# A change to a kernel

A Trainium2 kernel in raw Bass. Each change is traced through the code before it is run; then its result is given, and at the end why.

## The inputs

From the reference program:

~~~python
D_MODEL = 1024
BATCH = 1
SEQ = 256
DEPTH = 4
HEAD_DIM = 64
ROT_DIM = HEAD_DIM // 4
ROPE_THETA = 500000.0
N_MIXERS = 3
A_HEADS = D_MODEL // HEAD_DIM
A_KV_HEADS = 4
A_WINDOW = 128
WIN_BLK = 128
B_HEADS = D_MODEL // HEAD_DIM
B_GROUPS = ((128, 1), (512, 4), (2048, 16))
C_HEADS = D_MODEL // HEAD_DIM
MOBA_BLOCK = 256
MOBA_TOPK = 3
MOBA_QCHUNK = 16
D_FF = ((8 * D_MODEL + 3 * 256 - 1) // (3 * 256)) * 256
DN_ALPHA = (2 * DEPTH) ** 0.25
DN_BETA = (8 * DEPTH) ** -0.25
LN_EPS = 1e-5
NEG = -1e30
DEPTH_2 = 2
MEM_TOKENS = 256
N_BRANCH = 4
BRANCH_DIM = 512
CONV_DIM = 512
CONV_WIDTH = 3
DSA_HEADS = 8
DSA_HEAD_DIM = 64
IDX_HEADS = 8
IDX_DIM = 64
TOPK_MAX = 256
Q_BLOCK = 128
HG_HEADS = 4
HG_DK = 128
HG_DV = 128
HG_CHUNK = 64
MEM_HEADS = 4
MEM_HEAD_DIM = 128
ROT_DIM_2 = DSA_HEAD_DIM // 4
FFN_DIM = ((8 * D_MODEL // 3 + 255) // 256) * 256
EPS = 1e-6
IN_COLS = sum(SPLIT_SIZES)
_drawn_inputs = setup_inputs
def setup_inputs(seed=0):
    out = dict(first_inputs(seed))
    for name, value in second_inputs(seed + 1).items():
        if name != "x":
            out[name + "_2"] = value
    return out
def setup_inputs(seed=0):
    import zlib
    import numpy as np
    out = dict(_drawn_inputs(seed))
    spreads = {}
    factors = {'a_b_qkv': 2.876,
     'a_sinks': 5.562,
     'dsa_q_norm_2': 8.0,
     'dsa_k_norm_2': 8.0,
     'hgrn_lower_bounds_2': 4.111,
     'hgrn_out_norm_2': 5.581,
     'mem_norm_2': 8.0,
     'mem_q_norm_2': 8.0,
     'mem_k_norm_2': 8.0,
     'norm_ffn_2': 2.752}
    for name, (base, spread) in spreads.items():
        noise = np.random.default_rng([zlib.crc32(name.encode()), seed]).standard_normal(out[name].shape)
        drawn = base * np.exp(spread * noise) if base else spread * noise
        out[name] = __import__('jax').numpy.asarray(drawn.astype(out[name].dtype))
    for name, factor in factors.items():
        out[name] = (out[name] * factor).astype(out[name].dtype)
    return out
~~~

## The kernel

This version passes the check below. Parts that the changes do not touch are left out, as marked.

~~~python
from contextlib import ExitStack
import concourse.bass as bass
from concourse import mybir
import numpy as np
F32 = mybir.dt.float32
F32R = mybir.dt.float32r
I32 = mybir.dt.int32
ALU = mybir.AluOpType
ACT = mybir.ActivationFunctionType
AX = mybir.AxisListType
P = 128
SEQ, D = 256, 1024
T = SEQ // P
KC = D // P
NW = 512
# ... lines 16 to 18 left out
SLOTS = 3
HD, ROT = 64, 16
HALF = ROT // 2
THETA = 500000.0
DEPTH, DEPTH2 = 4, 2
ALPHA = (2 * DEPTH) ** 0.25
NEG = -1e30
TAKEN = -3e38
# ... lines 27 to 38 left out
PI_IN = 3.1415925
N_FIRST, N_LATE = 3, DEPTH2 * 9
SMALL = 64 + 64 + 64 + 8
class Steps:
    def __init__(self, eng, sem):
        self.eng, self.sem, self.n = eng, sem, 0
    def did(self, ins):
        ins.then_inc(self.sem, 1)
        self.n += 1
    def settle(self, but=0):
        self.eng.wait_ge(self.sem, self.n - but)
def build(nc, x_in, positions, ln_g, ln_b, a_w_qkv, a_b_qkv, a_sinks, a_w_o, a_b_o, b_w_qkv, b_w_o, c_w_qkv, c_w_o,
# ... lines 51 to 53 left out
    with ctx:
        def sb(name, shape, dt=F32):
            return ctx.enter_context(nc.sbuf_tensor(name, shape, dt))
        def sem(name):
            return ctx.enter_context(nc.semaphore(name))
# ... lines 59 to 74 left out
        sm = sb("sm", [P, 3, 768])
        pts = sb("pts", [P, 2, 768])
# ... lines 77 to 93 left out
        sk8 = sb("sk8", [P, 2, 16])
# ... lines 95 to 103 left out
        abo = arena[:, 5120:6144]
# ... lines 105 to 120 left out
        HSTATE = [blk(0)[:, 0:512], blk(0)[:, 512:1024], blk(2)[:, 0:512]]
# ... lines 122 to 127 left out
        banks = {n: ctx.enter_context(nc.psum_tensor(f"bank_{n}", [P, 512], F32))
                 for n in ("L0", "L1", "S0", "S1", "T0", "T1", "O0", "O1")}
        LB, SB, TB, OB = (["L0", "L1"], ["S0", "S1"], ["T0", "T1"], ["O0", "O1"])
        QB = SB + LB
        ACC = [["S0", "S1"], ["O0", "O1"]]
        raw_full = [[sem(f"raw_full{q}_{h}") for h in range(2)] for q in range(SLOTS)]
        hi_done, lo_done = sem("hi_done"), sem("lo_done")
        lin_done = sem("lin_done")
        aev, dev = sem("act_evacuated"), sem("dve_evacuated")
        draw_full = [sem("draw_full0"), sem("draw_full1")]
        dhi_done, dlo_done = sem("dhi_done"), sem("dlo_done")
        down_done = sem("down_done")
        sum_done = sem("sum_done")
        silu_done, h_done = sem("silu_done"), sem("hidden_done")
        tp_done = sem("transposed")
        thi_done, tlo_done = sem("thi_done"), sem("tlo_done")
        turn_done = sem("turn_done")
        rope_done = sem("rope_done")
# ... lines 146 to 152 stand in the diff
        in_full, out_full = sem("in_full"), sem("out_full")
        loaded, late_loaded = sem("loaded"), sem("late_loaded")
        gb_full, rows_full = sem("gb_full"), sem("rows_full")
        const_done = sem("const_done")
        trig = sem("trig")
        rel_done, rel_used = sem("rel_done"), sem("rel_used")
        sel_done = sem("sel_done")
        conv_done = sem("conv_done")
        hg_act, hg_dve, hg_pe = sem("hg_act"), sem("hg_dve"), sem("hg_pe")
        dve_step, act_step, pool_step = sem("dve_step"), sem("act_step"), sem("pool_step")
        stages = []
# ... lines 164 to 170 stand in the diff
            return st
        def load_gains(rows, after):
            add("gains", rows=rows, after=after)
            n["gb"] += len(rows)
        def split(src, ready, dst, nkc=KC, inside=False):
            st = add("split", src=src, ready=ready, dst=dst, nkc=nkc)
            st["deferred"] = inside
            n["tp"] += nkc // 2
            n["sg"] += nkc // 2
            return (tlo_done, [[st["at"]["sg"] + k // 2 + 1 for k in range(nkc)]] * T, dst)
        second, last_ffn = [None], [None]
        def finishes(w, t, last):
            n["lin"] += 1
# ... lines 184 to 190 stand in the diff
            second[0] = None
            if lhs:
                for half in range(2):
                    chunks.append(([(0, cols(weights, half * NW, (half + 1) * NW))], KC, NW))
                for t in range(T):
                    for half in range(2):
                        finishes(n["w"] + half, t, t == T - 1)
                n["w"] += 2
            else:
                last_ffn[0]["then"] = st
            n["dev"] += 2 * T
            n["stat"] += T
            n["xr"] += T
            n["tp"] += 2 * T
            n["sg"] += 2 * T
            second[0] = st
            return (tlo_done, [[st["at"]["sg"] + 2 * t + k // 4 + 1 for k in range(KC)] for t in range(T)], (xt_hi, xt_lo))
        def linear(lhs, loads, ncols, evac, nkc=KC, turned=False, func=ACT.Copy, narrow=None, after=(),
                   into=LB, mid=None, inside=None, **kw):
# ... lines 210 to 220 left out
        def pair(lhs, loads, evac, kws):
            st = add("pair", lhs=lhs, second=second[0], evac=evac, w=n["w"],
                     two=[dict(evac=evac, w=n["w"] + q, ncols=NW, turned=False, narrow=None, func=ACT.Copy, **kw)
# ... lines 224 to 239 left out
        def turn(src, ready, dst, nb_=4):
# ... lines 241 to 245 left out
            add("rope", buf=buf, nh=nh, table=table, after=after)
            n["rope"] += 1
            return (rope_done, n["rope"])
        def headnorm(buf, nh, hd, gain, after, gate=None):
            add("headnorm", buf=buf, nh=nh, hd=hd, gain=gain, after=after, gate=gate)
# ... lines 251 to 257 stand in the diff
                st["deferred"] = True
            for st in fill:
                st["kind"] = "fill"
            bank0 = 0
            for u in units:
                u["bank0"] = bank0
                u["seg0"], u["ttr0"], u["p0"], u["tp0"], u["pt0"] = n["seg"], n["ttr"], n["p"], n["tp"], n["pt"]
                u["pieces"], off, bank, used = [], 0, 0, 0
                for row, (pieces, _, _) in enumerate(u["rows"]):
                    for mask, products in pieces:
                        width = sum(c for _, _, c in products)
                        if used + width > NW:
                            bank, used = bank + 1, 0
                        u["pieces"].append((row, off, width, bank, used, mask, products))
                        off, used = off + width, used + width
                u["cols"], u["banks"] = off, bank + 1
                per_bank = 3 * P if off > NW else NW
                u["turns"] = [(c, min(c + per_bank, off)) for c in range(0, off, per_bank)]
                bank0 += u["banks"]
                n["seg"] += u["banks"]
# ... lines 278 to 284 stand in the diff
            st = add("ffn", lhs=lhs, second=second[0], w=n["w"], d=n["d"], wu=w_up, wd=w_dn, alpha=alpha,
                     evacuate=evacuate, index=n["ffn"], mem=mem, then=None, mem_split=None)
            second[0], last_ffn[0] = None, st
            n["ffn"] += 1
            for j in range(FJ):
# ... lines 290 to 327 left out
        lhs = split(x, x_is, (xt_hi, xt_lo))
        for i in range(DEPTH):
            kind, j = i % 3, i // 3
            if kind == 0:
# ... lines 332 to 343 left out
                is_in = pair(lhs, [a_cols(2), a_cols(0)], "bias",
                             [dict(tk=tks[0], c=2, v=vv, inn=n["inn"]), dict(tk=tks[1], c=0, v=vv, inn=n["inn"])])
                if i == 0:
                    add("masks")
                k_ok = rope(heads(tks[0]), 8, 0, is_in[0])
                pair_end()
# ... lines 350 to 355 stand in the diff
                turn(tks[1], q_ok, qT[:, 0:4])
                first = (turn_done, n["turn"])
                behind = [turn(tk, ok, qT[:, 4:8])]
                units = []
                for h in range(16):
                    kv, rows = h // 4, []
                    for t in range(T):
                        m, nk = causal(1, t)
# ... lines 364 to 368 left out
                o_is = attention(units, HD ** -0.5, [(turn_done, n["turn"]), (dev, n["dev"])], first, behind, in_twos=True)
                wo, bias = a_w_o[j], True
            elif kind == 1:
# ... lines 372 to 374 left out
                def b_cols(which, g, half):
                    c0 = (g * 3 + which) * D + half * NW
                    return [(0, cols(b_w_qkv[j], c0, c0 + NW))]
                for half in range(2):
# ... lines 379 to 388 left out
                    for which, g in todo:
# ... lines 390 to 393 left out
                        st = linear(lhs, b_cols(which, g, half), NW, "act", dst=dst, after=after)
                        done = (aev, n["aev"])
                        if which < 2:
                            ok = rope(dst.rearrange("p t (h d) -> p t h d", d=HD), 8, 0, done)
                        for f in pend:
# ... lines 399 to 407 stand in the diff
                                [(masks[:, 2:4, :], prod[0:2]), (masks[:, 4, :], prod[2:3])]
# ... lines 409 to 415 stand in the diff
                kT = blk(2, 2048).rearrange("p (h s) -> p h s", s=SEQ)
                vv = blk(4, 2048).rearrange("p (t c) -> p t c", t=T)
                def c_cols(c):
                    return [(0, cols(c_w_qkv[j], c * NW, (c + 1) * NW))]
# ... lines 420 to 426 left out
                for c in range(2, 6):
                    which, half = c // 2, c % 2
# ... lines 429 to 438 left out
                units = []
                for h in range(16):
                    rows = []
                    for t in range(T):
                        m, nk = causal(0, t)
                        rows.append(([(m, [(head_ap(qT, h, t * P, t * P + P), head_ap(kT, h, 0, nk), nk)])],
                                     [vv[:, s, h * HD:h * HD + HD] for s in range(nk // P)],
                                     r[:, t, h * HD:h * HD + HD]))
                    units.append(dict(rows=rows, dv=HD, sink=None))
                o_is = attention(units, HD ** -0.5, [(aev, n["aev"])], (turn_done, n["turn"]), [st], in_twos=True)
                wo, bias = c_w_o[j], False
            load_gains([ln_g[i, 0], ln_b[i, 0]], [o_is, (x_ready, n["xr"])])
# ... lines 451 to 457 stand in the diff
                ffn(lhs, w_gate_up[i], w_down[i], ALPHA)
                lhs = renorm("layer", r, ALPHA)
                x_is = (x_ready, n["xr"])
            else:
                m = mem_rows(0, [x_is])
                m_is = (x_ready, n["xr"])
# ... lines 464 to 468 left out
        for l in range(DEPTH2):
# ... lines 470 to 480 left out
            sel = smflat[:, 1536:2048].rearrange("p (t c) -> p t c", t=T)
# ... lines 482 to 528 left out
            units = []
# ... lines 530 to 534 left out
            o_is = attention(units, 128 ** -0.5, [], (turn_done, n["turn"]), [], fill=[st], ps=ps2, rounds=6)
# ... lines 536 to 547 left out
            fill = [linear(lhs, w_cols(c0), NW, "act", turned=True, dst=blk(b_).rearrange("p (h s) -> p h s", s=SEQ), after=[])
# ... lines 549 to 623 left out
        full, count = [], [0] * SLOTS
        for w, (loads, _, _) in enumerate(chunks):
# ... lines 626 to 785 left out
        def _(act):
# ... lines 787 to 803 left out
            def rows_hi(st, t):
                for g in range(2):
                    q = st["at"]["tp"] + 2 * t + g
                    act.wait_ge(tp_done, q + 1)
                    act.activation(xt_hi[:, 4 * g:4 * g + 4, t * P:(t + 1) * P],
                                   banks[TB[q % 2]][:, :].rearrange("p (k s) -> p k s", s=P), ACT.Copy).then_inc(thi_done, 1)
            def group_hi(st, g):
                hi, q = st["dst"][0], st["at"]["tp"] + g
                act.wait_ge(tp_done, q + 1)
                act.activation(hi[:, 2 * g:2 * g + 2, :], banks[TB[q % 2]][:, :].rearrange("p (k s) -> p k s", s=SEQ),
                               ACT.Copy).then_inc(thi_done, 1)
            def evacuated(st, t, bank):
                act.wait_ge(lin_done, lin_at[st["w"], t])
                ps = banks[bank]
                if st["turned"]:
                    act.activation(st["dst"][:, 2 * t:2 * t + 2, :], ps[:, :].rearrange("p (h s) -> p h s", s=SEQ),
                                   st["func"]).then_inc(aev, 1)
                elif st["narrow"]:
# ... lines 822 to 825 left out
                    act.activation(iwb[:, t, :], ps[:, 192:200], ACT.Copy, scale=8 ** -0.5).then_inc(aev, 1)
                else:
                    act.activation(st["dst"][:, t, :], ps[:, 0:st["ncols"]], st["func"]).then_inc(aev, 1)
# ... lines 829 to 832 left out
            for st in stages:
# ... lines 834 to 842 left out
                elif st["kind"] == "bound_logs":
# ... lines 844 to 848 left out
                    act.activation(lbp[:, 5, :], lbp[:, 4, :], ACT.Ln, bias=1.0).then_inc(trig, 1)
# ... lines 850 to 890 left out
                elif st["kind"] == "turn":
                    for t in range(T):
                        act.wait_ge(tp_done, at["tp"] + t + 1)
                        act.activation(st["dst"][:, 0:st["nb"], t * P:t * P + P],
                                       banks[TB[(at["tp"] + t) % 2]][:, 0:st["nb"] * P].rearrange("p (h s) -> p h s", s=P),
                                       ACT.Copy).then_inc(turn_done, 1)
                elif st["kind"] == "attention":
                    U = st["units"]
                    def exps(i):
                        u, k = U[i], at["unit"] + i
                        act.wait_ge(nb_done, k + 1)
                        if u["sink"]:
                            j, h = u["sink"]
                            step.did(act.activation(es[:, k % 4, 0:len(u["rows"])], nb[:, k % 4, 0:len(u["rows"])], ACT.Exp,
                                                    bias=sinks[:, j, h:h + 1]))
                        for row in range(len(u["rows"])):
                            mine = [q for q in u["pieces"] if q[0] == row]
                            q = slice(mine[0][1], mine[-1][1] + mine[-1][2])
# ... lines 909 to 914 stand in the diff
                        act.wait_ge(pv_done, k + 1)
                        for row, (_, _, o) in enumerate(u["rows"]):
                            ins = act.activation(o, banks[OB[k % 2]][:, row * u["dv"]:(row + 1) * u["dv"]], ACT.Copy,
                                                 scale=rl[:, k % 4, row:row + 1])
                        ins.then_inc(o_done, 1)
                    steps = len(U) + 3
                    for late in st["fill"]:
                        after(late)
# ... lines 923 to 928 stand in the diff
                            split_hi(*split_at(st["fill"], i, steps))
                        for late, t in ends(st["fill"], i - 1, steps):
                            evacuated(late, t, LB[t])
                    for late, t in ends(st["fill"], steps - 1, steps):
                        evacuated(late, t, LB[t])
                elif st["kind"] == "ffn":
                    w0, d0 = st["w"], st["d"]
                    then, mem_split = st["then"], st["mem_split"]
                    def hi_down(j):
# ... lines 938 to 941 left out
                        for k in range(2):
                            act.activation(dhi[d % 2, k][:, :], draw[:, d % 2, k, :], ACT.Copy).then_inc(dhi_done, 1)
# ... lines 944 to 947 left out
                    def hidden_hi(j, t=None):
                        q = at["tp"] + j + (t == 1)
                        ts = slice(0, SEQ) if t is None else slice(t * P, (t + 1) * P)
                        act.wait_ge(tp_done, q + 1)
# ... lines 952 to 985 left out
                elif st["kind"] == "select":
# ... lines 987 to 989 left out
                    for e in range(4 * T):
                        t, k = e // 4, at["rel"] + e
                        nk = P * (t + 1)
                        act.wait_ge(s_done, at["seg"] + e + 1)
                        if k >= 2:
                            act.wait_ge(rel_used, k - 1)
                        act.activation(relu2[:, k % 2, :, 0:nk],
                                       banks[SB[(at["seg"] + e) % 2]][:, :].rearrange("p (h s) -> p h s", s=SEQ)[:, :, 0:nk],
                                       ACT.Relu, scale=HD ** -0.5).then_inc(rel_done, 1)
# ... lines 999 to 1001 left out
                elif st["kind"] == "decay_logs":
                    ha, hd_, hp = st["counts"]
                    act.wait_ge(aev, st["aev_z"])
# ... lines 1005 to 1008 left out
                    act.activation(blk(2), blk(2), ACT.Ln, bias=1.0).then_inc(hg_act, 1)
                elif st["kind"] == "decay_sums":
                    ha, hd_, hp = st["counts"]
                    if st["l"] > 0:
# ... lines 1013 to 1017 left out
                        act.activation(blk(7), blk(7), ACT.Ln, bias=1.0).then_inc(hg_act, 1)
# ... lines 1019 to 1029 left out
                elif st["kind"] == "hgrn":
                    ha, hd_, hp = st["counts"]
                    late = st["fill"]
                    for t in range(T):
                        act.wait_ge(tp_done, at["tp"] + t + 1)
# ... lines 1035 to 1040 left out
                    for t in range(T):
                        act.wait_ge(hg_pe, hp + T + 3 + t + 1)
                        act.activation(hyc[:, t, :], banks[OB[t]][:, :], ACT.Copy).then_inc(hg_act, 1)
        @block.vector
        def _(dve):
            step = Steps(dve, dve_step)
            splitting = [0]
            def split_lo(w, halves=(0, 1)):
                if w >= WIDE:
                    return
                _, nkc, ncols = chunks[w]
# ... lines 1052 to 1067 left out
            def group_lo(st, g):
                hi, lo = st["dst"]
                dve.wait_ge(thi_done, st["at"]["sg"] + g + 1)
                dve.tensor_tensor(lo[:, 2 * g:2 * g + 2, :],
                                  banks[TB[(st["at"]["tp"] + g) % 2]][:, :].rearrange("p (k s) -> p k s", s=SEQ),
                                  hi[:, 2 * g:2 * g + 2, :].bitcast(F32), ALU.subtract).then_inc(tlo_done, 1)
            def add_residual(st, t, h):
                dst, cs = st["dst"], slice(h * NW, (h + 1) * NW)
                if st["lhs"]:
                    dve.wait_ge(lin_done, lin_at[st["w"] + h, t])
# ... lines 1078 to 1089 stand in the diff
                    dve.wait_ge(dev, st["at"]["dev"] + 2 * t + h + 1)
                    step.did(dve.bn_stats(bns[:, t, h, :], st["dst"][:, t, h * NW:(h + 1) * NW]))
            def statistics(st, t):
                if st["norm"] == "layer":
                    step.settle()
# ... lines 1095 to 1097 left out
                    dve.tensor_tensor_reduce(out=smflat[:, 0:D], in0=st["dst"][:, t, :], in1=st["dst"][:, t, :], scale=1.0,
                                             scalar=0.0, op0=ALU.mult, op1=ALU.add,
                                             accum_out=vst[:, t:t + 1]).then_inc(var_done, 1)
# ... lines 1101 to 1104 left out
                    step.did(dve.scalar_tensor_tensor(out=x[:, t, :], in0=st["dst"][:, t, :], scalar=mv[:, t, 0:1],
                                                      in1=gb[:, 0, :], op0=ALU.subtract, op1=ALU.mult))
# ... lines 1107 to 1115 left out
                    dve.scalar_tensor_tensor(out=r[:, t, :], in0=st["dst"][:, t, :], scalar=rs[:, t:t + 1],
                                             in1=gb[:, 0, :], op0=ALU.mult, op1=ALU.mult).then_inc(x_ready, 1)
# ... lines 1118 to 1130 left out
            def biased(st, t, bank):
                dve.wait_ge(rows_full, 16 * st["inn"])
                dve.wait_ge(lin_done, lin_at[st["w"], t])
                ps, c0 = banks[bank], st["c"] * NW
                if st["c"] < 2:
                    dve.tensor_tensor(st["tk"][:, t, :], ps[:, :], abias[:, c0:c0 + NW], ALU.add).then_inc(dev, 1)
# ... lines 1137 to 1141 left out
                dve.tensor_tensor(st["v"][:, t, :], ps[:, 256:512], abias[:, c0 + 256:c0 + 512], ALU.add).then_inc(dev, 1)
# ... lines 1143 to 1151 left out
            def lifted(w, t, half, bank, held, first=False):
                gate, gate_is = held
                h0 = half * NW
                dve.wait_ge(aev, gate_is)
                dve.wait_ge(lin_done, lin_at[w, t])
                if first:
                    dve.tensor_tensor(r[:, t, h0:h0 + NW], gate[:, t, :], banks[bank][:, :], ALU.mult).then_inc(dev, 1)
# ... lines 1159 to 1162 left out
            for st in stages:
                at = st["at"]
                if st["kind"] == "setup":
# ... lines 1166 to 1199 left out
                    for dst, a in ((rope_s, r_), (rope_c, c_)):
                        ins = dve.tensor_scalar(dst[:, :, :, :].rearrange("p b t c -> p (b t c)"), a, PI_IN, -PI_IN,
# ... lines 1202 to 1204 left out
                    ins.then_inc(trig, 1)
# ... lines 1206 to 1253 left out
                elif st["kind"] == "pair":
                    a, b = st["two"]
                    split_upto(st["w"] + 1)
                    if st["evac"] == "bias":
                        biased(a, 0, LB[0])
                    if st["second"]:
                        rows_lo(st["second"], 1)
                    if st["evac"] == "bias":
                        biased(b, 0, LB[1])
# ... lines 1263 to 1268 stand in the diff
                elif st["kind"] == "renorm":
                    w = st["w"]
                    if st["lhs"]:
                        split_upto(w + 1)
                        if st["second"]:
# ... lines 1274 to 1300 left out
                elif st["kind"] == "rope":
# ... lines 1302 to 1306 left out
                    cs, sn = (f[:, st["table"]].unsqueeze(2).to_broadcast([P, T, nh, HALF]) for f in (rope_c, rope_s))
# ... lines 1308 to 1313 left out
                elif st["kind"] == "dup":
                    dve.wait_ge(rope_done, at["rope"])
                    dve.tensor_copy(st["buf"][:, :, :, HD:2 * HD], st["buf"][:, :, :, 0:HD]).then_inc(rope_done, 1)
                elif st["kind"] == "headnorm":
                    nh, hd = st["nh"], st["hd"]
                    dve.wait_ge(*st["after"])
                    dve.wait_ge(x_ready, at["xr"])
# ... lines 1321 to 1338 left out
                elif st["kind"] == "norms":
                    count = at["stat"]
                    if st["layer"]:
# ... lines 1342 to 1348 left out
                        for t in range(T):
                            dve.wait_ge(var_done, count + t + 1)
# ... lines 1351 to 1353 left out
                        for t in range(T):
                            dve.wait_ge(rstd_done, count + t + 1)
# ... lines 1356 to 1360 left out
                    if at["xr"]:
                        dve.wait_ge(x_ready, at["xr"])
# ... lines 1363 to 1365 left out
                    for t in range(T):
                        dve.wait_ge(rstd_done, count + t + 1)
                        dve.scalar_tensor_tensor(out=r[:, t, :], in0=x[:, t, :], scalar=rs[:, t:t + 1], in1=mix_gain,
                                                 op0=ALU.mult, op1=ALU.mult).then_inc(x_ready, 1)
                elif st["kind"] == "attention":
                    U = st["units"]
                    if at["sel"]:
                        dve.wait_ge(sel_done, at["sel"])
# ... lines 1374 to 1396 stand in the diff
                    def copies(i):
                        u, k = U[i], at["unit"] + i
# ... lines 1399 to 1404 stand in the diff
                    def reciprocal(i):
                        u, k = U[i], at["unit"] + i
                        count = len(u["rows"])
                        dve.wait_ge(p_done, k + 1)
                        if u["sink"]:
                            step.did(dve.tensor_tensor(ls[:, k % 4, 0:count], ls[:, k % 4, 0:count], es[:, k % 4, 0:count],
                                                       ALU.add))
                            step.settle()
                        dve.reciprocal(rl[:, k % 4, 0:count], ls[:, k % 4, 0:count]).then_inc(rl_done, 1)
# ... lines 1414 to 1424 left out
                elif st["kind"] == "ffn":
# ... lines 1426 to 1448 left out
                            dve.scalar_tensor_tensor(out=x[:, t, q], in0=x[:, t, q], scalar=st["alpha"],
                                                     in1=banks[ACC[t][h]][:, :], op0=ALU.mult, op1=ALU.add).then_inc(dev, 1)
# ... lines 1451 to 1465 left out
                    for j in range(2, FJ - 1):
# ... lines 1467 to 1472 left out
                        if st["mem"] and j == 4:
                            dve.wait_ge(rows_full, 16 * st["mem"]["inn"])
# ... lines 1475 to 1630 left out
                        step.did(dve.tensor_scalar(st["sel"][:, t, 0:P * (t + 1)], score[t][:, left, :], TAKEN / 2, NEG,
                                                   ALU.is_gt, ALU.mult))
                    for t in range(T):
                        step.settle(1 - t)
                        dve.tensor_tensor(st["sel"][:, t, 0:P * (t + 1)], st["sel"][:, t, 0:P * (t + 1)], causal(0, t)[0],
                                          ALU.add).then_inc(sel_done, 1)
        @block.tensor
        def _(pe):
            held = {}
            def take(bank):
                if bank in held:
                    pe.wait_ge(*held.pop(bank))
# ... lines 1643 to 1694 left out
            def three(bank, lhs, w, t, ks, first=False, rows=False):
                ready, values, (xh, xl) = lhs
                wh, wl = wide(whi, w, KC, NW), wide(wlo, w, KC, NW)
                for k in ks:
                    if rows and k % 2 == 0:
                        pe.wait_ge(ready, values[t][k + 1])
                    if first and k in (0, KC // 2):
                        pe.wait_ge(lo_done, 2 * w + 1 + (k > 0))
                    for q, (xx, ww) in enumerate(((xh, wh), (xl, wh), (xh, wl))):
                        mm = pe.matmul(banks[bank][:, :], xx[:, k, t * P:(t + 1) * P], ww[:, k, :],
                                       start=(k == 0 and q == 0), stop=(k == KC - 1 and q == 2))
                if ks[-1] == KC - 1:
                    mm.then_inc(lin_done, 1)
            def turn_group(st, g):
                pe.wait_ge(*st["ready"])
                name = TB[(st["at"]["tp"] + g) % 2]
                take(name)
                for k in range(2):
                    for t in range(T):
                        c0, o0 = (2 * g + k) * P, k * SEQ + t * P
                        mm = pe.transpose(banks[name][:, o0:o0 + P], st["src"][:, t, c0:c0 + P], ident[:, :])
                mm.then_inc(tp_done, 1)
                held[name] = (tlo_done, st["at"]["sg"] + g + 1)
            ALL, LATE = list(range(KC)), 6
            for st in stages:
# ... lines 1720 to 1740 left out
                elif st["kind"] == "lifts":
                    w = st["w"]
                    ready, values, (xh, xl) = st["lhs"]
                    for t in range(T):
                        for h in range(2):
# ... lines 1746 to 1748 left out
                            for k in range(4):
                                if t == 0 and k % 2 == 0:
                                    pe.wait_ge(ready, values[0][k + 1])
                                    pe.wait_ge(lo_done, 2 * (w + h) + 1 + k // 2)
                                for q, (xx, ww) in enumerate(((xh, wh), (xl, wh), (xh, wl))):
                                    mm = pe.matmul(banks[name][:, :], xx[:, k, t * P:(t + 1) * P], ww[:, k, :],
                                                   start=(k == 0 and q == 0), stop=(k == 3 and q == 2))
                            mm.then_inc(lin_done, 1)
# ... lines 1757 to 1782 left out
                elif st["kind"] == "attention":
                    U = st["units"]
                    pe.wait_ge(*st["first"])
                    def scores(i):
                        u, was = U[i], -1
                        for q, (row, off, width, bank, b0, m, products) in enumerate(u["pieces"]):
# ... lines 1789 to 1791 left out
                            for qq, kk, nk in products:
                                mm = pe.matmul(banks[name][:, b0:b0 + nk], qq, kk, start=True, stop=True)
                                b0 += nk
                            was = bank
                            if q + 1 == len(u["pieces"]) or u["pieces"][q + 1][3] != bank:
# ... lines 1797 to 1812 stand in the diff
                        for q, (c0, c1) in enumerate(u["turns"]):
                            name = TB[(u["tp0"] + q) % 2]
                            take(name)
# ... lines 1816 to 1827 stand in the diff
                                mm = pe.matmul(banks[name][:, row * u["dv"]:(row + 1) * u["dv"]],
                                               pts[:, k % 2, c * P:(c + 1) * P], v, start=(q == 0), stop=(q == len(vs) - 1))
                                c += 1
                        mm.then_inc(pv_done, 1)
                        held[name] = (o_done, k + 1)
# ... lines 1833 to 1848 left out
                elif st["kind"] == "ffn":
                    w0, d0, sg0, tp0, h0 = st["w"], st["d"], at["sg"], at["tp"], at["h"]
# ... lines 1851 to 1858 left out
                    def turned_hidden(j, t=None):
                        q = j + (t == 1)
                        name = TB[(tp0 + q) % 2]
                        pe.wait_ge(h_done, h0 + 1 + max(turn_of(j, t_) for t_ in ((0, 1) if t is None else (t,))))
                        take(name)
                        for k in range(2):
                            for t_ in ((0, 1) if t is None else (t,)):
                                o0 = k * SEQ + t_ * P if t is None else k * P
                                mm = pe.transpose(banks[name][:, o0:o0 + P], hid[:, j % 2, t_, k * P:(k + 1) * P], ident[:, :])
                        mm.then_inc(tp_done, 1)
                        held[name] = (tlo_done, sg0 + q + 1)
                    def down(j, t, ks=(0, 1)):
# ... lines 1871 to 1875 left out
                        for k in ks:
                            pe.wait_ge(dlo_done, 2 * d + k + 1)
                            for h in range(2):
                                n_ = slice(h * NW, (h + 1) * NW)
                                for q, (yy, ww) in enumerate(((yt_hi, dhi[d % 2, k][:, n_]), (yt_lo, dhi[d % 2, k][:, n_]),
                                                              (yt_hi, dlo[:, d % 2, k, n_]))):
                                    mm = pe.matmul(banks[ACC[t][h]][:, :], yy[:, 2 * b + k, t * P:(t + 1) * P], ww,
                                                   start=(j == 0 and k == 0 and q == 0),
                                                   stop=(j == FJ - 1 and k == 1 and q == 2))
                        if t == 1 and ks[-1] == 1:
                            mm.then_inc(down_done, 1)
                        elif j == FJ - 1 and t == 0:
                            mm.then_inc(sum_done, 1)
# ... lines 1889 to 2015 left out
~~~

## The check

Each version is built for the chip and then run in the instruction-level simulator with its race detector on. The run must end, and the outputs must be finite and agree with the reference within bounds. A version can fail by a data race, a semaphore race, a deadlock, NaN or inf, wrong values, a read of memory that it has not written, or a refusal by the build. The simulator fills memory that was never written with NaN and refuses most reads of bytes that still belong to an earlier tile. The race detector takes semaphore waits and drains, with what follows from them, as order. Queue order serves between TensorE's matmuls and transposes, except in the row-tile case below; on another engine it does not order a compute instruction's write after an earlier compute instruction's read, whatever the distance. It also counts as data races, when nothing orders them, two engines on one PSUM bank and 32-partition quadrant, reads included; two matmuls from different row tiles of one tiling mode into one bank and quadrant; and two Pool instructions in which different Q7 cores both read or both write the same 16 partitions, the cores being counted from each operand's start partition. A wait on an engine's compute instruction covers its earlier compute instructions. Most reads of SBUF or PSUM bytes last written under another tensor's name are refused, padding included.

## Change 1, to the kernel above

~~~diff
--- before.py
+++ after.py
@@ -146,7 +146,7 @@
         s_done = sem("s_done")
         ttr_done, nb_done = sem("ttr_done"), sem("nb_done")
         p_done = sem("p_done")
-        pt_done, rl_done = sem("pt_done"), sem("rl_done")
+        pt_done, pt_act_done, rl_done = sem("pt_done"), sem("pt_act_done"), sem("rl_done")
         pv_done, o_done = sem("pv_done"), sem("o_done")
         var_done, rstd_done = sem("var_done"), sem("rstd_done")
         x_ready = sem("x_ready")
@@ -164,7 +164,7 @@
         chunks = []
         lin_at, fin = {}, {}
         n = dict(lin=0, w=0, d=0, aev=0, dev=0, tp=0, sg=0, turn=0, rope=0, seg=0, unit=0, stat=0, ffn=0, gb=0,
-                 xr=0, h=0, ttr=0, p=0, pt=0, rel=0, conv=0, hga=0, hgd=0, hgp=0, sel=0, inn=0)
+                 xr=0, h=0, ttr=0, p=0, pt=0, pta=0, rel=0, conv=0, hga=0, hgd=0, hgp=0, sel=0, inn=0)
         def add(kind, **kw):
             st = dict(kind=kind, at=dict(n), deferred=False, **kw)
             stages.append(st)
@@ -184,7 +184,7 @@
             lin_at[w, t] = n["lin"]
             if last:
                 fin[w] = n["lin"]
-        def renorm(norm, dst, alpha, lhs=None, weights=None, bias=None):
+        def renorm(norm, dst, alpha, lhs=None, weights=None, bias=False):
             st = add("renorm", norm=norm, dst=dst, alpha=alpha, lhs=lhs, bias=bias, w=n["w"], gbv=n["gb"],
                      rows=x if norm == "layer" else r, second=second[0] if lhs else None,
                      when=[(x_ready, n["xr"] + t + 1) for t in range(T)])
@@ -251,7 +251,7 @@
             n["stat"] += 1
             n["rope"] += 1
             return (rope_done, n["rope"])
-        def attention(units, scale, ready, first, behind, lead=2, in_twos=False, fill=(), ps=sm, rounds=0):
+        def attention(units, scale, ready, first, behind, lead=2, in_twos=False, fill=(), ps=sm, rounds=0, shared=False):
             add("attention", units=units, scale=scale, ready=ready, first=first, behind=behind, lead=lead, in_twos=in_twos,
                 fill=fill, ps=ps, qb=SB if fill else QB, rounds=rounds)
             for st in behind:
@@ -278,7 +278,9 @@
                 n["ttr"] += len(u["pieces"])
                 n["p"] += 1
                 n["tp"] += len(u["turns"])
-                n["pt"] += len(u["turns"])
+                u["pta0"], u["by_act"] = n["pta"], [shared and q > 0 for q in range(len(u["turns"]))]
+                n["pta"] += sum(u["by_act"])
+                n["pt"] += len(u["turns"]) - sum(u["by_act"])
             n["unit"] += len(units)
             return (o_done, n["unit"])
         def ffn(lhs, w_up, w_dn, alpha, evacuate=False, mem=None):
@@ -350,6 +352,7 @@
                 q_ok = rope(heads(tks[1]), 8, 0, is_in[1])
                 turn(tks[0], k_ok, kT)
                 add("exp_table")
+                add("biased_rows", inn=n["inn"])
                 tk = next_tok()
                 linear(lhs, a_cols(1), NW, "bias", tk=tk, c=1, v=vv, inn=n["inn"])
                 ok = rope(heads(tk), 8, 0, (dev, n["dev"]))
@@ -399,9 +402,9 @@
                             turn(*f)
                         pend = [(dst, ok, (qT, kT)[which][g])] if which < 2 else []
                     units = []
-                    for h in range(8):
-                        hh = half * 8 + h
-                        for t in range(T):
+                    for pair_ in range(4):
+                        for t, h in [(t, h) for t in range(T) for h in (2 * pair_, 2 * pair_ + 1)]:
+                            hh = half * 8 + h
                             k0, nk = (P, P) if t == 0 else (0, SEQ)
                             prod = [(head_ap(qT[g], h, t * P, t * P + P), head_ap(kT[g], h, 0, nk), nk) for g in range(3)]
                             pieces = [(masks[:, 2:5, P:SEQ], prod)] if t == 0 else \
@@ -409,7 +412,7 @@
                             rows = [(pieces, [vv[g][:, s, h * HD:h * HD + HD] for g in range(3) for s in range(nk // P)],
                                      r[:, t, hh * HD:hh * HD + HD])]
                             units.append(dict(rows=rows, dv=HD, sink=None))
-                    o_is = attention(units, HD ** -0.5, [(aev, n["aev"])], (turn_done, n["turn"]), [st], lead=1)
+                    o_is = attention(units, HD ** -0.5, [(aev, n["aev"])], (turn_done, n["turn"]), [st], lead=1, in_twos=True, shared=True)
                 wo, bias = b_w_o[j], False
             else:
                 qT = blk(0, 2048).rearrange("p (h s) -> p h s", s=SEQ)
@@ -451,7 +454,7 @@
             lhs = split(r, o_is, (xt_hi, xt_lo))
             if i == 1:
                 add("bound_logs")
-            lhs = renorm("layer", r, ALPHA, lhs, wo, abo if bias else None)
+            lhs = renorm("layer", r, ALPHA, lhs, wo, bias)
             x_is = (x_ready, n["xr"])
             load_gains([ln_g[i, 1], ln_b[i, 1]], [x_is])
             if i < DEPTH - 1:
@@ -909,6 +912,15 @@
                             ins = act.activation(st["ps"][:, k % 3, q], st["ps"][:, k % 3, q], ACT.Exp, bias=nb[:, k % 4, row:row + 1],
                                                  scale=st["scale"], accum_out=ls[:, k % 4, row:row + 1])
                         ins.then_inc(p_done, 1)
+                    def copies(i):
+                        u, k = U[i], at["unit"] + i
+                        for q, (c0, c1) in enumerate(u["turns"]):
+                            if u["by_act"][q]:
+                                if k >= 2:
+                                    act.wait_ge(pv_done, k - 1)
+                                act.wait_ge(tp_done, u["tp0"] + q + 1)
+                                act.activation(pts[:, k % 2, c0:c1], banks[TB[(u["tp0"] + q) % 2]][:, 0:c1 - c0], ACT.Copy) \
+                                   .then_inc(pt_act_done, 1)
                     def evacuate(i):
                         u, k = U[i], at["unit"] + i
                         act.wait_ge(rl_done, k + 1)
@@ -923,6 +935,8 @@
                     for i in range(steps):
                         if i < len(U):
                             exps(i)
+                        if 2 <= i < len(U) + 2:
+                            copies(i - 2)
                         if i >= 3:
                             evacuate(i - 3)
                         if split_at(st["fill"], i, steps):
@@ -1078,12 +1092,9 @@
                     ps = banks[LB[h]]
                 else:
                     ps = banks[ACC[t][h]]
-                ins = dve.scalar_tensor_tensor(out=dst[:, t, cs], in0=x[:, t, cs], scalar=st["alpha"], in1=ps[:, :],
+                ins = dve.scalar_tensor_tensor(out=dst[:, t, cs], in0=x[:, t, cs],
+                                               scalar=1.0 if st["bias"] else st["alpha"], in1=ps[:, :],
                                                op0=ALU.mult, op1=ALU.add)
-                if st["bias"] is not None:
-                    step.did(ins)
-                    step.settle()
-                    ins = dve.tensor_tensor(dst[:, t, cs], dst[:, t, cs], st["bias"][:, cs], ALU.add)
                 ins.then_inc(dev, 1)
             def half_statistics(st, t, h):
                 if st["norm"] == "layer":
@@ -1263,6 +1274,12 @@
                     split_upto(st["w"] + 2)
                     if st["evac"] == "bias":
                         biased(a, 1, LB[0])
+                elif st["kind"] == "biased_rows":
+                    dve.wait_ge(rows_full, 16 * st["inn"])
+                    for t in range(T):
+                        step.did(dve.scalar_tensor_tensor(out=x[:, t, :], in0=x[:, t, :], scalar=ALPHA, in1=abo, op0=ALU.mult,
+                                                          op1=ALU.add))
+                    step.settle()
                 elif st["kind"] == "pair_end":
                     if st["of"]["evac"] == "bias":
                         biased(st["of"]["two"][1], 1, LB[1])
@@ -1374,23 +1391,19 @@
                     def maxima(i):
                         u, k = U[i], at["unit"] + i
                         count = len(u["rows"])
+                        least = sk8[:, u["sink"][0], u["sink"][1]:u["sink"][1] + 1] if u["sink"] else TAKEN
                         for q, (row, off, width, bank, b0, m, products) in enumerate(u["pieces"]):
                             dve.wait_ge(s_done, u["seg0"] + bank + 1)
                             shape = (lambda f: f) if len(m.shape) == 2 else \
                                 (lambda f: f.rearrange("p (g c) -> p g c", g=len(products)))
                             dve.tensor_tensor_reduce(out=shape(st["ps"][:, k % 3, off:off + width]),
                                                      in0=shape(banks[st["qb"][(u["bank0"] + bank) % len(st["qb"])]][:, b0:b0 + width]), in1=m,
-                                                     scale=1.0, scalar=TAKEN, op0=ALU.add, op1=ALU.max,
+                                                     scale=1.0, scalar=least, op0=ALU.add, op1=ALU.max,
                                                      accum_out=mxs[:, k % 4, q:q + 1]).then_inc(ttr_done, 1)
                         dve.wait_ge(ttr_done, u["ttr0"] + len(u["pieces"]))
                         mx, one = mxs[:, k % 4, 0:count], mx1[:, k % 4, 0:count]
                         if len(u["pieces"]) > count:
                             step.did(dve.tensor_reduce(one, mxs[:, k % 4, 0:len(u["pieces"])], AX.X, ALU.max))
-                            step.settle()
-                            mx = one
-                        if u["sink"]:
-                            j, h = u["sink"]
-                            step.did(dve.tensor_tensor(one, mx, sk8[:, j, h:h + 1].to_broadcast([P, count]), ALU.max))
                             step.settle()
                             mx = one
                         dve.tensor_scalar(nb[:, k % 4, 0:count], mx, -st["scale"], None, ALU.mult).then_inc(nb_done, 1)
@@ -1399,6 +1412,8 @@
                         if k >= 2:
                             dve.wait_ge(pv_done, k - 1)
                         for q, (c0, c1) in enumerate(u["turns"]):
+                            if u["by_act"][q]:
+                                continue
                             dve.wait_ge(tp_done, u["tp0"] + q + 1)
                             dve.tensor_copy(pts[:, k % 2, c0:c1], banks[TB[(u["tp0"] + q) % 2]][:, 0:c1 - c0]) \
                                .then_inc(pt_done, 1)
@@ -1797,16 +1812,20 @@
                                 mm.then_inc(s_done, 1)
                                 held[name] = (ttr_done, u["ttr0"] + q + 1)
                     def scores_of_two(i):
-                        two = [(v, st["qb"][v["bank0"] % len(st["qb"])]) for v in U[i:i + 2]]
-                        for _, name in two:
-                            take(name)
-                        for q, pieces in enumerate(zip(*(v["pieces"] for v, _ in two))):
-                            for (v, name), (row, off, width, bank, b0, m, products) in zip(two, pieces):
-                                mm = pe.matmul(banks[name][:, b0:b0 + width], products[0][0], products[0][1],
-                                               start=True, stop=True)
-                                if q + 1 == len(v["pieces"]):
-                                    mm.then_inc(s_done, 1)
-                                    held[name] = (ttr_done, v["ttr0"] + q + 1)
+                        two = U[i:i + 2]
+                        name = lambda v, bank: st["qb"][(v["bank0"] + bank) % len(st["qb"])]
+                        for v in two:
+                            for bank in range(v["banks"]):
+                                take(name(v, bank))
+                        for q, pieces in enumerate(zip(*(v["pieces"] for v in two))):
+                            for e in range(len(pieces[0][6])):
+                                for v, (row, off, width, bank, b0, m, products) in zip(two, pieces):
+                                    qq, kk, nk = products[e]
+                                    b1 = b0 + sum(c for _, _, c in products[:e])
+                                    mm = pe.matmul(banks[name(v, bank)][:, b1:b1 + nk], qq, kk, start=True, stop=True)
+                                    if e + 1 == len(products) and (q + 1 == len(v["pieces"]) or v["pieces"][q + 1][3] != bank):
+                                        mm.then_inc(s_done, 1)
+                                        held[name(v, bank)] = (ttr_done, v["ttr0"] + q + 1)
                     def turned(i):
                         u, k = U[i], at["unit"] + i
                         pe.wait_ge(p_done, k + 1)
@@ -1816,12 +1835,15 @@
                             for c in range(c0, c1, P):
                                 mm = pe.transpose(banks[name][:, c - c0:c - c0 + P], st["ps"][:, k % 3, c:c + P], ident[:, :])
                             mm.then_inc(tp_done, 1)
-                            held[name] = (pt_done, u["pt0"] + q + 1)
+                            held[name] = (pt_act_done, u["pta0"] + sum(u["by_act"][:q + 1])) if u["by_act"][q] else \
+                                (pt_done, u["pt0"] + q + 1 - sum(u["by_act"][:q + 1]))
                     def values_(i):
                         u, k = U[i], at["unit"] + i
                         name = OB[k % 2]
                         take(name)
-                        pe.wait_ge(pt_done, u["pt0"] + len(u["turns"]))
+                        pe.wait_ge(pt_done, u["pt0"] + len(u["turns"]) - sum(u["by_act"]))
+                        if any(u["by_act"]):
+                            pe.wait_ge(pt_act_done, u["pta0"] + sum(u["by_act"]))
                         c = 0
                         for row, (_, vs, _) in enumerate(u["rows"]):
                             for q, v in enumerate(vs):
~~~

### Trace

1. The diff, hunk by hunk.
- Semaphore `pt_act_done` and counter `pta` are new.
- `renorm` takes `bias=False` in place of an access pattern.
- `attention` takes `shared`. `u["by_act"]` marks turns q > 0, and `pt` and `pta` share the turn count.
- A `biased_rows` stage follows `exp_table` (x, abo, `rows_full`).
- The kind 1 units are reordered to (t, head pair), with `in_twos=True, shared=True, lead=1`.
- The `renorm` call passes the boolean.
- ACT gets `copies` (TB banks, `pts`), called after `exps(i)` for unit i-2.
- `add_residual` drops its bias add and takes scale 1.0 where biased.
- DVE gets the `biased_rows` body.
- `maxima` seeds its reduce with `sk8` and drops the sink max.
- DVE `copies` skips ACT's turns.
- `scores_of_two` is rewritten for several banks and products.
- `turned` and `values_` hold and wait on two semaphores.

2. `biased_rows`: are x and abo ready, and is anyone still reading x? It waits `rows_full` for 16*inn, the value that `biased` uses for the same input group. The load of abo itself is in left-out lines. At i = 0, PE transposes x. `group_lo` on DVE waits `thi_done`, which follows `tp_done`, so those reads are over. At i = 3 the pair runs `rows_lo(st["second"], 1)` first, which has the same chain. `step.settle()` then covers both writes before `add_residual` reads x.
   The value is ALPHA*x + abo, then 1.0 times that plus PSUM, which equals the old sum. The removed settle served only the in-place second add, and `half_statistics` still waits `dev`. No fault is visible.

3. `maxima` seed. `least` is `sk8[:, j, h:h+1]`, a [P, 1] float32 operand, in place of an immediate. The old code took max(row maximum, sk8). A max reduce seeded with sk8 gives the same per piece, hence per row. The skill's VectorE page allows [P, 1] scalar operands in general. It does not say whether this builder call takes one in `scalar`, so a refusal stays a small possibility. `sk8` was already read under the same name.

4. Turns and counts in kind 1. A t=0 unit has 384 columns, one turn, `by_act=[False]`. A t=1 unit has 768 columns, turns (0,384) and (384,768), `by_act=[False, True]`.
   For the t=1 unit, turn 0 is held by `pt_done` at pt0+1-0 and turn 1 by `pt_act_done` at pta0+1. `values_` waits pt0+2-1 and pta0+1. These agree with the increments.
   ACT's write of `pts[:, k % 2, 384:768]` waits `pv_done` k-1, so unit k-2 has been consumed. T0 and T1 are separate banks, so ACT and DVE do not meet in one.

5. Did DVE lose a wait it needed? `maxima(k)` writes `ps[:, k % 3]`, and DVE no longer waits on `tp_done` of unit k-3's second turn, which reads columns 384:768.
   The unit order repeats t = 0, 0, 1, 1. Unit 2 (t=1) shares its slot with unit 5, which is t=0 and writes only 0:384. Unit 3 shares with unit 6, which writes all 768. `maxima(6)` waits on an `s_done` from PE, which covers `turned(3)` if PE issues that earlier. The PE loop is in left-out lines 1833 to 1848. The printed lines leave this order undecided.

6. Banks in `scores_of_two`, with QB = S0, S1, L0, L1. Units 0 and 1 take bank0 0 and 1, so S0 and S1. Unit 2 has bank0 = 2: piece 0 (512 columns) goes to L0 and piece 1 (256) to L1. Unit 3 has bank0 = 4: S0 and S1.
   The pair (2, 3) takes four distinct banks, with S0 and S1 released by `ttr_done` of units 0 and 1. Even and odd heads therefore write different banks at any one time, and reuse passes through `take`. No row-tile conflict is seen.

7. Which `s_done` value belongs to which bank? With s the count before unit 2, seg0 is s for unit 2 and s+2 for unit 3, since `n["seg"] += u["banks"]` adds 2.
   PE runs `for q, pieces in enumerate(zip(...))`, then `for e`, then `for v`:
   - q=0, e=0: unit 2 into L0, unit 3 into S0, no increment.
   - q=0, e=1: unit 2 into L0, next piece's bank differs, `s_done` = s+1. Unit 3 into S0, `s_done` = s+2.
   - q=1, e=0: unit 2 into L1, `s_done` = s+3. Unit 3 into S1, `s_done` = s+4.

   DVE's `maxima` for unit 2 does `dve.wait_ge(s_done, u["seg0"] + bank + 1)`. Piece 0 waits s+1, which is right. Piece 1 waits s+2, but s+2 is posted by unit 3's bank S0. The matmul into L1 comes after that increment in PE order and posts only at s+3.

8. Could another wait cover L1? Between the two reduces of unit 2 DVE issues nothing else, and the wait on `ttr_done` comes after both. What it waited on earlier concerns earlier units. A wait on s+2 covers PE's work up to that increment, and the L1 matmul is the next instruction.
   So PE's write of L1 and the `tensor_tensor_reduce` read of L1 have no order. They also touch the same bank in all four quadrants from two engines, which the skill's PSUM page describes as a collision. Unit 3 is not affected: its waits are s+3 and s+4, both after S0, and s+4 is S1's own.

9. Does this happen elsewhere? Every t=1 pair has it: (2,3), (6,7), (10,11), (14,15) in each half. A t=0 pair has one bank each, so its increments s+1 and s+2 match. The kind 2 units have 128+256 = 384 columns, one bank, so they match as well. The fault is first met at i = 1 in the first t=1 pair. The old `scores` issued one unit's banks in sequence, so its counts matched.

10. Weighing. The L1 read is unordered on any schedule that pairs units 2 and 3. If the unseen PE loop paired units otherwise, `zip` would meet unequal piece lists, a different failure. A refusal of the `sk8` operand is less likely, and the slot question of step 5 ranks below the certain gap. The forecast is a data race on a PSUM score bank between TensorE and VectorE, during the first attention with three groups.

Verdict before the run: it fails with a data race (chance of passing: 4 in 100).

### Result

The version failed with a data race.

~~~text
PsumBankConflict: PSUM bank conflict (core 0): DVE READ(bank_L1) and the earlier PE WRITE(bank_L1) both use PSUM bank 1, partitions 0-31, and nothing orders them: the earlier instruction is PE instruction #1783 and engine DVE is only synchronized with PE instructions through #1782.
Prior Instruction I-10462 :  PE Matmult out=[dt.float32@bank_L1_set:[[512, 128], [1, 256]]] in=[dt.float32@arena_set+5120:[[9216, 64], [1, 256]], dt.float32@arena_set+2176:[[9216, 64], [1, 128]]] start_tensor_calc=True stop_tensor_calc=True tile_size=(64, 128) tile_position=(0, 0)  update:S[s_done]++1
Current Instruction I-4937 : DVE TENSOR_TENSOR_REDUCE_ADD_MAX wait:S[s_done]>=20 out=[dt.float32@sm_set+512:[[2304, 128], [1, 256]], dt.float32@small_set+65:[[112, 128], [1, 1]]] in=[dt.float32@bank_L1_set:[[512, 128], [1, 256]], dt.float32@masks_set+1024:[[1280, 128], [1, 256]], -300000000000000000000000000000000000000, 1] isa_opcode=174 verify=True op_name=TENSOR_TENSOR_REDUCE_ADD_MAX rd1_en=True subdim=0 shape=CustomDveShape.TTSS imm2=0.0 row=1 perf_max=0 stateful=False 
~~~

## Trying a fix

Step 7 found this fault. The wait on `s_done` for 20 is s+2 with s = 18: unit 3's S0 posts it, PE #1782. PE #1783 writes unit 2's third product into `bank_L1` and posts 21, which DVE must await. Step 5's lost `tp_done` wait on ACT's turns is mended too.

~~~diff
--- before.py
+++ after.py
@@ -1393,6 +1393,7 @@
                         count = len(u["rows"])
                         least = sk8[:, u["sink"][0], u["sink"][1]:u["sink"][1] + 1] if u["sink"] else TAKEN
+                        seg, stride = (U[i - i % 2]["seg0"] + i % 2, 2) if st["in_twos"] else (u["seg0"], 1)
                         for q, (row, off, width, bank, b0, m, products) in enumerate(u["pieces"]):
-                            dve.wait_ge(s_done, u["seg0"] + bank + 1)
+                            dve.wait_ge(s_done, seg + stride * bank + 1)
                             shape = (lambda f: f) if len(m.shape) == 2 else \
                                 (lambda f: f.rearrange("p (g c) -> p g c", g=len(products)))
@@ -1413,7 +1414,7 @@
                             dve.wait_ge(pv_done, k - 1)
                         for q, (c0, c1) in enumerate(u["turns"]):
+                            dve.wait_ge(tp_done, u["tp0"] + q + 1)
                             if u["by_act"][q]:
                                 continue
-                            dve.wait_ge(tp_done, u["tp0"] + q + 1)
                             dve.tensor_copy(pts[:, k % 2, c0:c1], banks[TB[(u["tp0"] + q) % 2]][:, 0:c1 - c0]) \
                                .then_inc(pt_done, 1)
~~~

Unit 2 now waits s+1 and s+3, unit 3 s+2 and s+4, as PE posts them; one-bank pairs keep their counts. The pair's four banks are taken before its first matmul, so the later count adds no cycle. The restored `tp_done` wait orders the next score write after both turns, and ACT's copies need only maxima that likely come earlier on DVE. A count in the left-out loops, now reached for the first time, remains the main risk. Chance of passing: 80 in 100.

The patched version passed the check.

The run confirms the new wait values; nothing was run on a chip. The patch cures the fault. The restored `tp_done` wait was not tested alone; it gives up DVE running ahead of the turns that ACT copies. That hunk, and the forecast on DVE's order, guess at left-out loops. "ACT's copies need only maxima" is false: they also wait on `tp_done` and `pv_done`. No other printed wait needs mending.

## Why change 1 failed

A wait covers only instructions up to the one that posts its value; the rule comes from the message and the code. The earlier `scores` issued one unit's banks in sequence, which made `bank + 1` right. A chip would be exposed too: the Trainium skill's PSUM page says that the hardware does not arbitrate such a collision and that reads return wrong data; stale scores are also possible (not run).

The trace in hindsight. The forecast of the trace was right, and steps 7 and 8 decided it.

Step 4 has one false reason: "T0 and T1 are separate banks, so ACT and DVE do not meet in one". Unit 1's only turn has the same parity as unit 2's turn 1, so DVE and ACT both read that bank. What orders them is `held` and `take` through `pt_done` and `pt_act_done`.

Step 5 rested on the left-out PE loop. The patched version puts the `tp_done` wait back, so its pass does not tell whether the slot reuse was safe without it. It keeps the `sk8` scalar, which settles the build doubt of step 3 and the refusal raised in step 10. Step 10's "paired units otherwise" was a guess; the run shows units 2 and 3 paired.

To carry over. When a change reorders a producer's instructions that increment one shared semaphore, list the increments in the new issue order and check each consumer's wait value against the increment that its own data needs.
